# A change to a kernel

A Trainium2 kernel in Tile for eight cores. Each change is traced through the code before it is run; then its result is given, and at the end why.

## The inputs

From the reference program:

~~~python
D_MODEL = 1024
BATCH = 1
SEQ = 1024
DEPTH = 1
N_BRANCH = 3
A_WIDTH = D_MODEL
A_GROUPS = 4
A_CHUNK = 128
B_HEADS = 8
B_HEAD_DIM = 64
B_WIDTH = B_HEADS * B_HEAD_DIM
Q_BLOCK = 128
C_HEADS = 8
C_HEAD_DIM = 64
C_WIDTH = C_HEADS * C_HEAD_DIM
C_DECAY_LORA = 64
C_AAA_LORA = 64
C_MV_LORA = 32
C_GATE_LORA = 128
C_GN_EPS = 64e-5
D_FF = ((8 * D_MODEL // 3 + 255) // 256) * 256
A_COLS = 2 * A_WIDTH
B_COLS = 3 * B_WIDTH + B_HEADS
C_COLS = 3 * C_WIDTH + C_DECAY_LORA + C_AAA_LORA + C_GATE_LORA
G_COLS = N_BRANCH * D_MODEL
IN_COLS = A_COLS + B_COLS + C_COLS + G_COLS
IN_SPLITS = (A_COLS, A_COLS + B_COLS, A_COLS + B_COLS + C_COLS)
B_SPLITS = (B_WIDTH, 2 * B_WIDTH, 3 * B_WIDTH)
C_SPLITS = (C_WIDTH, 2 * C_WIDTH, 3 * C_WIDTH, 3 * C_WIDTH + C_DECAY_LORA,
            3 * C_WIDTH + C_DECAY_LORA + C_AAA_LORA)
NORM_EPS = 1e-6
LN_EPS = 1e-5
kernel_name = 'hybrid_gated_gmlp_fox_rwkv7'
_first_inputs = setup_float32
_narrow_inputs = setup_float32
~~~

The reference program's inputs, by name, type and shape, before any split over the cores:

~~~text
x: bfloat16 [1, 1024, 1024]
norm_mix: bfloat16 [1, 1024]
w_in: bfloat16 [1, 1024, 8456]
gate_bias: bfloat16 [1, 3, 1024]
a_ln_g: bfloat16 [1, 1024]
a_ln_b: bfloat16 [1, 1024]
a_w_s: bfloat16 [1, 4, 128, 128]
a_b_s: bfloat16 [1, 4, 128]
b_f_bias: bfloat16 [1, 8]
c_mu: bfloat16 [1, 1792]
c_w0: bfloat16 [1, 512]
c_w_up: bfloat16 [1, 64, 512]
c_a0: bfloat16 [1, 512]
c_a_up: bfloat16 [1, 64, 512]
c_g_up: bfloat16 [1, 128, 512]
c_k_k: bfloat16 [1, 512]
c_k_a: bfloat16 [1, 512]
c_r_k: bfloat16 [1, 8, 64]
c_lnx_g: bfloat16 [1, 512]
c_lnx_b: bfloat16 [1, 512]
c_v0: bfloat16 [0, 512]
c_v_down: bfloat16 [0, 512, 32]
c_v_up: bfloat16 [0, 32, 512]
p_a: bfloat16 [1, 1024, 1024]
p_b: bfloat16 [1, 512, 1024]
p_c: bfloat16 [1, 512, 1024]
w_out: bfloat16 [1, 1024, 1024]
norm_ffn: bfloat16 [1, 1024]
w_gate_up: bfloat16 [1, 1024, 5632]
w_down: bfloat16 [1, 2816, 1024]
norm_final: bfloat16 [1024]
~~~

## The kernel

This version passes the check below. Parts that the changes do not touch are left out, as marked.

~~~python
import contextlib
import numpy as np
import ml_dtypes
import concourse.bass as bass
from concourse import mybir
from concourse.libnrt import PhysicalAddress, get_dma_mask_from_physical, logical_to_physical_core_id
BF = mybir.dt.bfloat16
F32 = mybir.dt.float32
AF = mybir.ActivationFunctionType
ALU = mybir.AluOpType
AX = ("core_a", "core_b", "hbm")
GRP = [list(range(8))]
B0, C0, G0 = 2048, 3592, 5384
EM05 = 0.6065306597126334
def input_shard_spec():
    d1 = (None, AX)
    return {
        "c_w0": d1, "c_a0": d1, "c_k_k": d1, "c_k_a": d1, "c_lnx_g": d1, "c_lnx_b": d1,
        "c_r_k": (None, AX, None), "b_f_bias": d1,
        "c_w_up": (None, None, AX), "c_a_up": (None, None, AX), "c_g_up": (None, None, AX),
    }
def _tables():
# ... lines 23 to 25 left out
    q = np.arange(128)
    cols = {}
    cols["ident"] = np.eye(128)
    cols["bones"] = (q[:, None] // 64 == q[None, :] // 64)
    cols["cen"] = np.eye(128) - (q[:, None] // 64 == q[None, :] // 64) / 64.0
    cols["ones"] = np.ones((128, 128))
    cols["identh"] = (s == t)
    cols["mbc"] = np.concatenate([(s < t), (s <= t)], axis=1)
    cols["mbcn"] = -0.5 * np.concatenate([(s < t), (s <= t)], axis=1)
    cols["ml1"] = -0.5 * ((s // 2 == t // 2) & (s % 2 == 1) & (t % 2 == 0))
    for l in range(6):
        n = 1 << l
        cols["mt%d" % l] = ((t // n) % 2 == 1) & (s // (2 * n) == t // (2 * n)) & ((s // n) % 2 == 0)
    cols["mneg"] = np.where(q[None, :] > q[:, None], -1e30, 0.0)
    cols["mup"] = (q[:, None] <= q[None, :])
    off, arrs, o = {}, [], 0
    for k, v in cols.items():
        v = np.asarray(v, dtype=np.float32)
        off[k] = (o, v.shape[1])
# ... lines 45 to 47 left out
def kernel(tc, ins, outs):
    nc = tc.nc
    V, S, G, T, DQ = nc.vector, nc.scalar, nc.gpsimd, nc.tensor, nc.sync
    tab, off = _tables()
    tabd = nc.inline_tensor(tab, name="ctab")
    NOSYNC = mybir.DependencyInfo(mybir.DependencyClass.NoSync, mybir.DependencyReason.DATA)
    SYNC = mybir.DependencyInfo(mybir.DependencyClass.Sync, mybir.DependencyReason.DATA)
    def act(out, in_, f, **kw):
        return S.activation(out, in_, f, **kw)
    def after(a, b):
        tc.add_manual_dep(a.ins, b.ins.name, NOSYNC, reason="table order")
    with contextlib.ExitStack() as es:
        cp = es.enter_context(tc.sbuf_pool(name="cp", bufs=1))
        pl = es.enter_context(tc.sbuf_pool(name="pl", bufs=1, side="right"))
        ps = es.enter_context(tc.psum_pool(name="ps", bufs=1))
# ... lines 63 to 67 left out
        def bank(dt=F32, tag="cr"):
            return ps.tile([128, 512 if dt == F32 else 1024], dt, tag=tag, name=tag, bufs={"cr": 3, "sb": 2, "nt": 3}[tag])
        def fbank(dt=F32):
            return bank(dt, "nt")
        def nbank(dt=F32):
            return bank(dt, "nt")
        def warm(n, tag="nt"):
            p = bank(F32, tag)
            for _ in range(n):
                T.matmul(p[:], C[:, 0:128], C[:, 0:512], start=True, stop=True)
        C = cp.tile([128, tab.shape[1]], BF, name="ctab_s")
        def cst(k):
            o, n = off[k]
            return C[:, o:o + n]
        def t1(n, w=512, dt=BF, tag=None, **kw):
            return p1.tile([128, w], dt, name=n, tag=tag or n, **kw)
        xo = cp.tile([128, 1024], BF, name="xo")
        rx_u = cp.tile([128, 8, 128], BF, name="rx_u")
        rx_v = cp.tile([128, 8, 128], BF, name="rx_v")
        rx_g = cp.tile([128, 8, 384], BF, name="rx_g")
        rx_yb = cp.tile([128, 8, 64], BF, name="rx_yb")
        rx_yc = cp.tile([64, 8, 128], BF, name="rx_yc")
        asT = cp.tile([128, 512], BF, name="asT")
        vec = cp.tile([128, 40], F32, name="vec")
        vom = cp.tile([128, 40], F32, name="vom")
        vhf = cp.tile([128, 40], F32, name="vhf")
        sc = cp.tile([128, 8], F32, name="sc")
        up = cp.tile([128, 8, 128], BF, name="up")
        vp = cp.tile([128, 8, 128], BF, name="vp")
        gp = cp.tile([128, 8, 384], BF, name="gp", tag="gp")
        payb = cp.tile([128, 8, 64], BF, name="payb")
        payc = cp.tile([64, 1024], BF, name="payc")
        xT = p0.tile([128, 8, 1024], BF, name="xT")
        WL = pl.tile([128, 8, 576], BF, name="WL", tag="gh")
        W5, Wlo = WL[:, :, 0:320], WL[:, :, 320:576]
        WU = p0.tile([128, 8, 706], BF, name="WU")
        wup = p1.tile([128, 64], BF, name="wup")
        gupw = p1.tile([128, 64], BF, name="gupw")
        stg = p1.tile([40, 128], BF, name="stg")
        fbt = p1.tile([128, 1], BF, name="fbt")
        fb32 = p1.tile([128, 1], F32, name="fb32")
        bsr = p1.tile([1, 512], BF, name="bsr")
# ... lines 110 to 112 left out
        stga = p1.tile([10, 128], BF, name="stga")
# ... lines 114 to 117 left out
        for i in range(8):
            xin.append(p1.tile([128, 1024], BF, tag=xtags[i % 5], name="xin"))
# ... lines 120 to 124 left out
        after(DQ.dma_start(out=Wlo, in_=win[:, :, C0 + 1536:C0 + 1792]), xl)
        for j, o in enumerate((C0 + 512, C0, C0 + 1024, B0, B0 + 512)):
            DQ.dma_start(out=W5[:, :, j * 64:(j + 1) * 64], in_=win[:, :, bass.ds(pid * 64 + o, 64)])
            if j == 1:
# ... lines 129 to 143 left out
        V.memset(sc[:, 4:5], 1.0)
        eps6, epsg, kkb, mhalf, one1 = (sc[:, i:i + 1] for i in range(5))
        def rpow(dst, src, eps):
            G.tensor_scalar(out=dst, in0=src, scalar1=eps, scalar2=None, op0=ALU.add)
            G.tensor_tensor(out=dst, in0=dst, in1=mhalf, op=ALU.pow)
        for j, k in enumerate(("c_k_k", "c_w0", "c_a0", "c_k_a", "c_lnx_g", "c_lnx_b")):
            G.dma_start(out=stg[j:1 + j, :].rearrange("o (a j) -> o a j", a=2), in_=ins[k][0:1, None, :].to_broadcast([1, 2, 64]))
        G.dma_start(out=stg[6:7, :].rearrange("o (a j) -> o a j", a=2), in_=ins["c_r_k"][0][0:1, None, :].to_broadcast([1, 2, 64]))
        G.dma_start(out=stg[13:21, :], in_=ins["norm_ffn"][0].rearrange("(k p) -> k p", p=128))
        G.dma_start(out=fbt[:], in_=ins["b_f_bias"][0:1, :].to_broadcast([128, 1]))
        G.dma_start(out=bsr[:], in_=ins["a_b_s"][0].rearrange("g t -> (g t)")[None, :])
        gm = cp.tile([128, 8], F32, name="gm")
        vn_ = ["kk", "w0", "a0", "ka", "lxg", "lxb", "rk", "mur", "muk", "muv"]
        ix = {n: 10 + i for i, n in enumerate(vn_)}
        def vc(n, t=vec):
            return t[:, ix[n]:ix[n] + 1]
        gffn = vec[:, 23:31]
        def sl(h):
            return slice(64 * h, 64 * h + 64)
        def cs(g):
            return slice(64 * g, 64 * g + 64)
        def v3(t, b=64):
            return t[:].rearrange("p (a b) -> p a b", b=b)
        xoT = p0.tile([128, 8, 128], BF, name="xoT")
        ssx = cp.tile([128, 24], F32, name="ssx")
# ... lines 169 to 172 left out
        e3 = p1.tile([128, 8, 65], BF, name="e3")
        G.memset(e3[:, :, 0:1], 1.0)
        wm = p1.tile([128, 512], BF, name="wm", tag="vnat")
        V.memset(wm[:], 0.0)
        xh = {}
        def sq_a(i):
            j = p1.tile([128, 1024], BF, tag="prT", name="sqa", bufs=2)
            act(j[:], xs[i][:], AF.Square, accum_out=ssx[:, i:i + 1])
        def sq_v(i):
            j = p1.tile([128, 1024], BF, tag="pr", name="sqv", bufs=2)
            V.scalar_tensor_tensor(out=j[:], in0=xs[i][:], scalar=1.0, in1=xs[i][:], op0=ALU.mult, op1=ALU.mult, accum_out=ssx[:, i:i + 1])
        def rstd(a, b):
            act(ssx[:, 9 + a:9 + b], ssx[:, a:b], AF.Ln, bias=eps6)
            act(ssx[:, 9 + a:9 + b], ssx[:, 9 + a:9 + b], AF.Exp, scale=-0.5)
        def scale(i, e=None):
            xh[i] = p1.tile([128, 1024], BF, tag="F%d" % (i % 4 + 1), name="xh")
            (e or V).tensor_scalar(out=xh[i][:], in0=xs[i][:], scalar1=ssx[:, 9 + i:10 + i], scalar2=None, op0=ALU.mult)
        pts = {}
        def trans(i, h, c):
            if h not in pts:
                pts[h] = [bank(BF, "sb"), bank(BF, "sb"), nbank(BF), nbank(BF)] if h == 0 else [bank(BF), bank(BF), bank(BF), fbank(BF)]
            for k in range(8):
                o = (k % 2) * 512 + c * 128
                T.transpose(pts[h][k // 2][:, o:o + 128], xh[i][:, k * 128:(k + 1) * 128], idt)
        def evac(h, k, e):
            src = pts[h][k // 2][:, (k % 2) * 512:(k % 2) * 512 + 512]
            dst = xT[:, k, h * 512:h * 512 + 512]
            if e == "a":
                act(dst, src, AF.Copy, scale=gm[:, k:k + 1])
            else:
                V.tensor_scalar(out=dst, in0=src, scalar1=gm[:, k:k + 1], scalar2=None, op0=ALU.mult)
        def hs_mm(j):
            p = bank()
            for k in range(8):
                for h in range(2):
                    T.matmul(p[sl(h), :], W5[:, k, j * 64:(j + 1) * 64], xT[:, k, h * 512:h * 512 + 512], start=(k == 0), stop=(k == 7))
            return p
        def hs_a(t, p, mu):
            act(t[:], p[:], AF.Copy, scale=vc(mu, vom))
        def hs_v(t, p, mu):
            V.scalar_tensor_tensor(out=t[:, 1:512], in0=p[:, 0:511], scalar=vc(mu), in1=t[:, 1:512], op0=ALU.mult, op1=ALU.add)
            V.scalar_tensor_tensor(out=t[64:128, 0:1], in0=p[0:64, 511:512], scalar=vc(mu)[0:64, :], in1=t[64:128, 0:1], op0=ALU.mult, op1=ALU.add)
        kT, rT, vT = t1("kT"), t1("rT"), t1("vT")
        kks, kkr, kkT = t1("kks"), t1("kkr"), t1("kkT")
        kn8 = p1.tile([128, 8], F32, name="kn8")
        rn8 = p1.tile([128, 8], BF, name="rn8")
# ... lines 219 to 221 left out
        eL = p1.tile([128, 8], F32, name="eL")
        fn = p1.tile([128, 8], F32, name="fn")
        fw = p1.tile([128, 40], F32, name="fw")
        fx = p1.tile([128, 8], F32, name="fx")
        kfb = p1.tile([128, 1], F32, name="kfb")
        ar = p1.tile([128, 8, 128], BF, name="ar", tag="ar")
        bT, kaT, kp, kf, bpos = t1("bT"), t1("kaT"), t1("kp"), t1("kf"), t1("bpos")
        lop = p1.tile([128, 2, 129], BF, name="lop")
        lall = p1.tile([128, 8, 258], BF, name="lall", tag="lall")
        qa = p1.tile([128, 1024], BF, name="qa")
        ka = p1.tile([128, 1024], BF, name="ka")
# ... lines 233 to 235 left out
        mupf = p1.tile([128, 256], F32, name="mupf")
        G.memset(mupf[:, 128:256], 1.0)
        BL = [p1.tile([128, 8, 64], BF, name="BL%d" % l) for l in range(1, 6)]
        idh = cst("identh")
        HG = [(h, g) for g in range(8) for h in range(2)]
        bmat = p1.tile([128, 8, 128], BF, name="bmat", tag="bmat")
        kmat = p1.tile([128, 8, 128], BF, name="kmat", tag="kmat")
        R1 = p1.tile([128, 8, 128], BF, name="R1", tag="R1")
        nat = {n: p1.tile([128, 8, 64], BF, name="nat" + n) for n in ("b", "k", "v")}
        bulk = []
        held = []
        def ld_bulk(out, in_):
            d = DQ.dma_start(out=out, in_=in_)
            prev = bulk[0] if len(bulk) < 4 else bulk[-3]
            tc.add_manual_dep(d.ins, prev.ins.name, SYNC, reason="few loads in flight")
            if held:
                tc.add_manual_dep(d.ins, held[0].ins.name, SYNC, reason="the exchange goes first")
            bulk.append(d)
        def a2a(dst, src):
            with tc.collective(replica_groups=GRP, shared_outs=[dst], sems=1) as cc:
                (recv,) = cc.sems
                cc.remote_dma_broadcast_einops(dst, src, remote_sem=recv, rearrange="R p S f -> S p R f")
                cc.wait_inc(recv, 16, acquire=[dst])
        def send(cc, sm, dst, src):
            cc.remote_dma_broadcast_einops(dst, src, remote_sem=sm, rearrange="R p S f -> S p R f")
            cc.wait_inc(sm, 16, acquire=[dst])
        def m4(n):
            return cst(n)[:, None, :].to_broadcast([128, 4, 128])
        def mh(n):
            return cst(n)[:, None, :].to_broadcast([128, 4, 64])
        def cA(s):
            return slice(256 * s, 256 * s + 256)
        def gA(s):
            return slice(4 * s, 4 * s + 4)
        ET = mybir.EngineType
        wgu = ins["w_gate_up"][0].rearrange("(k p) n -> p k n", p=128)
        gus = {}
        def load_half(t, j, s_, w):
            for k in range(0, 8, 4):
                ld_bulk(t[:, k:k + 4, 0:w], wgu[:, k:k + 4, 2816 * s_ + j * 512:2816 * s_ + j * 512 + w])
        def load_halves(pool, tag, hs_):
            w = 512 if hs_[0][0] < 5 else 256
            t = pool.tile([128, 8, len(hs_), w], BF, name="gu", tag=tag)
            for i, (j, s_) in enumerate(hs_):
                load_half(t[:, :, i, :], j, s_, w)
                gus[j, s_] = t[:, :, i, :]
# ... lines 282 to 284 left out
        def fill(us):
            while us > 0 and (side or main):
                turn[0] ^= 1
                q = side if side and (turn[0] or not main) else main
                try:
                    us -= next(q[0])
                except StopIteration:
                    q.pop(0)
        def drain(g):
            while g in side or g in main:
                q = side if g in side else main
                if q is main and side:
                    fill(0.01)
                    continue
                try:
                    next(q[0])
                except StopIteration:
                    q.pop(0)
        def natural():
            todo = []
            acc = [0.0]
            def tick(c):
                acc[0] += c
                if acc[0] > 0.36:
                    acc[0] = 0.0
                    if todo:
                        todo.pop(0)[1]()
                return c
            def flush(j):
                while todo and todo[0][0] <= j:
                    todo.pop(0)[1]()
            def gelu(j, dst, p, n, *extra):
                sqt = p1.tile([128, 4, 128], BF, name="gsq", bufs=2)
                tht = p1.tile([128, 4, 128], BF, name="gth", bufs=2)
                sq, th = sqt[:, 0:n, :], tht[:, 0:n, :]
                todo.append((j, lambda: act(sq, p, AF.Square, scale=0.044715 ** 0.5)))
                todo.append((j, lambda: [V.scalar_tensor_tensor(out=sq, in0=sq, scalar=1.0, in1=p, op0=ALU.add, op1=ALU.mult)] + [e() for e in extra]))
                todo.append((j, lambda: act(th, sq, AF.Tanh, scale=(2.0 / np.pi) ** 0.5)))
                todo.append((j, lambda: V.scalar_tensor_tensor(out=dst, in0=th, scalar=1.0, in1=p, op0=ALU.add, op1=ALU.mult)))
            j = 0
            for h in range(2):
                hs = slice(h * 512, h * 512 + 512)
                p = nbank()
                for k in range(8):
                    T.matmul(p[:], W5[:, k, 192:320], xT[:, k, hs], start=(k == 0), stop=(k == 7))
                    yield tick(0.264)
                def ev(p=p, hs=hs):
                    act(qa[0:64, hs], p[0:64, :], AF.Copy, scale=0.125)
                    act(ka[0:64, hs], p[64:128, :], AF.Copy)
                todo.append((j, ev))
                j += 1
            def ug(b, part=3):
                nonlocal j
                for h in range(2):
                    if not (part >> h) & 1:
                        continue
                    hs = slice(h * 512, h * 512 + 512)
                    flush(j - 3)
                    p = nbank()
                    for k in range(8):
                        T.matmul(p[:], WU[:, k, b * 128:(b + 1) * 128], xT[:, k, hs], start=(k == 0), stop=(k == 7))
                        yield tick(0.264)
                    if b == 0:
                        gelu(j, up[:, 4 * h:4 * h + 4, :], v3(p, 128), 4)
                        if h == 1:
                            todo.append((j, lambda: a2a(rx_u[:], up[:])))
                    else:
                        todo.append((j, lambda b=b, h=h, p=p: act(gp[:, 4 * h:4 * h + 4, (b - 1) * 128:b * 128], v3(p, 128), AF.Tanh, scale=0.5, bias=vhf[:, 19 + b:20 + b])))
                    j += 1
            yield from ug(1)
            vnat = p1.tile([128, 8, 64], BF, name="vnat", tag="vnat")
            box2.append(vnat)
            for q in range(4):
                flush(j - 3)
                p = nbank()
                pq = p[:, 0:386].rearrange("p (a b) -> p a b", b=193)
                for i in range(2):
# ... lines 362 to 365 left out
                gelu(j, vp[:, 2 * q:2 * q + 2, :], pq[:, :, 0:128], 2,
                     lambda q=q, pq=pq: act(vnat[:, q * 2:q * 2 + 2, :], pq[:, :, 128:192], AF.Copy),
                     lambda q=q, pq=pq: V.tensor_scalar(out=fn[:, 2 * q:2 * q + 2], in0=pq[:, :, 192], scalar1=fb32[:], scalar2=None, op0=ALU.add))
                if q == 3:
# ... lines 370 to 375 left out
        def natural2():
# ... lines 377 to 383 left out
            vn = late["vn"] = p1.tile([128, 1024], BF, name="vn", tag="F3")
# ... lines 385 to 403 left out
        def forget():
            act(mupf[:, 0:128], cst("mup"), AF.Copy)
            yield 0.3
            V.scalar_tensor_tensor(out=fw[:, 8:16], in0=fn[:], scalar=0.0, in1=fw[:, 0:8], op0=ALU.min, op1=ALU.subtract)
# ... lines 408 to 412 left out
            c3n = p1.tile([128, 8, 4], BF, name="c3n")
# ... lines 414 to 420 left out
            for h in range(2):
# ... lines 422 to 424 left out
                yield 0.3
                act(ka[64:67, h * 512:h * 512 + 512], p[64:67, :], AF.Copy)
        def attention():
            sts, prs, pbs, prTs, pos, ptps = {}, {}, {}, {}, {}, {}
            vnat = box2[0]
            for i in range(12):
# ... lines 431 to 433 left out
                if i < 8:
                    nk = (i + 1) * 128
                    st = p1.tile([128, 8], F32, name="st", bufs=6)
                    sts[i] = st
                    pbs[i] = []
                    for b in range((nk + 511) // 512):
                        w = min(512, nk - b * 512)
                        p = bank(F32, "cr" if i % 2 and i > 4 else "sb")
                        lastb = (b + 1) * 512 >= nk
                        T.matmul(p[:, 0:w], qa[0:67, i * 128:(i + 1) * 128], ka[0:67, b * 512:b * 512 + w], start=True, stop=not lastb)
# ... lines 444 to 446 left out
                        yield 0.264
                    for b, (p, w) in enumerate(pbs[i]):
                        V.tensor_reduce(out=st[:, b:b + 1], in_=p[:, 0:w], axis=mybir.AxisListType.X, op=ALU.max, negate=True)
                    if len(pbs[i]) == 2:
# ... lines 451 to 457 left out
                if 0 <= i - 1 < 8:
                    pr = p1.tile([128, 1024], BF, name="pr", bufs=2)
                    prs[i - 1] = pr
                    for b, (p, w) in enumerate(pbs.pop(i - 1)):
                        act(pr[:, b * 512:b * 512 + w], p[:, 0:w], AF.Exp, bias=sts[i - 1][:, 0:1], accum_out=sts[i - 1][:, 3 + b:4 + b])
                if 0 <= i - 2 < 8:
                    sj = sts[i - 2]
# ... lines 465 to 467 left out
                if 0 <= j - 1 < 8:
                    lastp.append(act(payb[:, j - 1, :], pos.pop(j - 1)[:, 0:64], AF.Copy, scale=sts.pop(j - 1)[:, 5:6]))
                if 0 <= i - 2 < 8:
                    prT = p1.tile([128, 1024], BF, name="prT", bufs=2)
                    prTs[i - 2] = prT
                    if i == 9:
                        act(prT[:, 0:512], ptp[:, 0:512], AF.Copy)
                        V.tensor_copy(prT[:, 512:1024], ptp[:, 512:1024])
                    elif i % 3 and i < 7:
                        act(prT[:, 0:(i - 1) * 128], ptp[:, 0:(i - 1) * 128], AF.Copy)
                    else:
                        V.tensor_copy(prT[:, 0:(i - 1) * 128], ptp[:, 0:(i - 1) * 128])
                yield 0.264
                if 0 <= j < 8:
                    po = bank() if j > 3 else fbank()
                    prT = prTs.pop(j)
                    for b in range(j + 1):
# ... lines 485 to 500 left out
        V.tensor_scalar(out=vom[:, 8:10], in0=vec[:, 8:10], scalar1=-1.0, scalar2=1.0, op0=ALU.mult, op1=ALU.add)
        V.tensor_scalar(out=gm[:], in0=vec[:, 0:8], scalar1=32.0, scalar2=None, op0=ALU.mult)
# ... lines 503 to 505 left out
        rstd(0, 2)
        scale(0)
        scale(1)
        trans(0, 0, 0)
        trans(1, 0, 1)
        sq_a(3)
        rstd(2, 4)
        scale(2)
        scale(3)
        trans(2, 0, 2)
        trans(3, 0, 3)
# ... lines 517 to 524 left out
        sq_v(7)
        scale(4)
        scale(5)
        scale(6)
        pt = bank(BF, "sb")
        for k in range(8):
# ... lines 531 to 539 left out
        V.tensor_tensor(out=xoT[:], in0=pt[:].rearrange("p (a b) -> p a b", b=128), in1=gm[:, :, None].to_broadcast([128, 8, 128]), op=ALU.mult)
        scale(7)
        scale(8)
        pl_ = bank(F32, "sb")
        for i in range(2):
# ... lines 545 to 561 left out
        for k in range(8):
            evac(1, k, "a" if k % 2 else "v")
        S.preload_act_table_set("exp_and_others")
        V.tensor_copy(vec[:, 10:31], pv[:, 0:21])
        V.tensor_scalar(out=vom[:, 10:31], in0=vec[:, 10:31], scalar1=-1.0, scalar2=1.0, op0=ALU.mult, op1=ALU.add)
        V.tensor_scalar(out=vhf[:, 10:31], in0=vec[:, 10:31], scalar1=0.5, scalar2=None, op0=ALU.mult)
        V.tensor_copy(fb32[:], fbt[:])
        V.tensor_scalar(out=kfb[:], in0=vc("ka", vhf), scalar1=-1.0, scalar2=1.0, op0=ALU.mult, op1=ALU.add)
        bst = cp.tile([128, 2, 6], F32, name="bst")
        rv = rx_v[:].rearrange("p a b -> p (a b)")
        mv = cp.tile([128, 4], F32, name="mv")
# ... lines 573 to 575 left out
        def branch(br, yt, w, nk):
            if br == 0:
                late["mrg"] = p1.tile([128, 8, 128], BF, name="mrg", tag="R1")
            mrg = late["mrg"]
            for n in range(2):
                p = nbank()
                for i in range(4):
                    m = n * 4 + i
# ... lines 584 to 587 left out
                gsl = gt[:, br * 8 + n * 4:br * 8 + n * 4 + 4, :]
                ns = slice(n * 4, n * 4 + 4)
                if br == 0:
                    V.scalar_tensor_tensor(out=mrg[:, ns, :], in0=gsl, scalar=1.0, in1=v3(p, 128), op0=ALU.add, op1=ALU.mult)
                else:
                    tmpm = p1.tile([128, 4, 128], BF, name="tmpm", tag="TT", bufs=2)
                    V.scalar_tensor_tensor(out=tmpm[:], in0=gsl, scalar=1.0, in1=v3(p, 128), op0=ALU.add, op1=ALU.mult)
                    V.tensor_tensor(out=(mrg if br == 2 else rowt[1])[:, ns, :], in0=mrg[:, ns, :], in1=tmpm[:], op=ALU.add)
        def row_a1():
            vn = late["vn"]
            yaT = cp.tile([128, 8, 128], BF, name="yaT", tag="up")
            for b in range(2):
                p = nbank()
                T.matmul(p[:], cst("ones")[0:1, :], bsr[:, b * 256:b * 256 + 256].rearrange("p (g t) -> p g t", t=128)[:, :, None, :].to_broadcast([1, 2, 2, 128]), start=True, stop=False)
                yield 0.27
                for i in range(4):
                    k = b * 4 + i
                    gs = slice((k // 2) * 128, (k // 2) * 128 + 128)
                    T.matmul(p[:, i * 128:(i + 1) * 128], vn[:, k * 128:(k + 1) * 128], asT[:, gs], start=False, stop=(i == 3))
                    if i % 2:
# ... lines 608 to 611 left out
        def row_a():
            yaT = rowt[0]
            for n, c in enumerate(branch(0, yaT, pa_w, 8)):
                yield c
                if n == 8:
                    ycT = p1.tile([128, 4, 128], BF, name="ycT", tag="X", bufs=2)
                    ycb.append(ycT)
                    V.tensor_copy(ycT[0:64, :, :], rx_yc[:, 0::2, :])
                    act(ycT[64:128, :, :], rx_yc[:, 1::2, :], AF.Copy)
        def row_b():
            yield from branch(2, ycb[0], pbc_w[:, 4:8, :], 4)
            rowt.append(cp.tile([128, 8, 128], BF, name="mT", tag="vp"))
        pk_ = hs_mm(0)
        hs_a(kT, pk_, "muk")
        bulk.append(V.tensor_tensor(out=la4[:, 1:8, :, 0], in0=la4[:, 1:8, :, 0], in1=la4[:, 0:7, :, 128], op=ALU.add))
# ... lines 627 to 629 left out
        tc.add_manual_dep(tr_.ins, bulk[0].ins.name, SYNC, reason="few loads in flight")
        pa_w = pl.tile([128, 8, 1024], BF, name="pa_w", tag="wa")
        pbc_w = pl.tile([128, 8, 1024], BF, name="pbc_w", tag="wbc")
        wo_w = pl.tile([128, 8, 1024], BF, name="wo_w", tag="wo")
# ... lines 634 to 636 left out
        lng = cp.tile([128, 1024], BF, name="lng")
        lnb = cp.tile([128, 1024], BF, name="lnb")
        nfin = cp.tile([128, 1024], BF, name="nfin")
        ld_bulk(lng[:], ins["a_ln_g"][0:1, :].to_broadcast([128, 1024]))
        ld_bulk(lnb[:], ins["a_ln_b"][0:1, :].to_broadcast([128, 1024]))
        ld_bulk(nfin[:], ins["norm_final"][None, :].to_broadcast([128, 1024]))
        pr_ = hs_mm(1)
        l1v = lall[:].rearrange("p (h s q) c -> p h s q c", h=2, s=2)[:, :, :, :, 0:128]
# ... lines 645 to 652 left out
        V.tensor_scalar(out=kkr[:], in0=kT[:], scalar1=vc("kk"), scalar2=None, op0=ALU.mult)
        V.tensor_tensor(out=kks[:], in0=kkr[:], in1=kkr[:], op=ALU.mult)
# ... lines 655 to 658 left out
        for s in range(2):
            act(ld[:, cA(s)], pw[:, cA(s)], AF.Tanh, scale=0.5, bias=vc("w0", vhf))
        act(ath[:], pa_[:], AF.Tanh, scale=0.5, bias=vc("a0", vhf))
        hs_a(rT, pr_, "mur")
        act(kf[:], ath[:], AF.Identity, scale=vc("ka", vhf), bias=kfb[:])
        V.tensor_scalar(out=ld[:, cA(0)], in0=ld[:, cA(0)], scalar1=-0.5 * EM05, scalar2=-0.5 * EM05, op0=ALU.mult, op1=ALU.add)
        V.tensor_scalar(out=kn8[:], in0=pkt[:, 0:8], scalar1=1e-24, scalar2=None, op0=ALU.max)
        for s in range(2):
            G.tensor_tensor(out=rn8[:, 4 * s:4 * s + 4], in0=kn8[:, 4 * s:4 * s + 4], in1=mhalf.to_broadcast([128, 4]), op=ALU.pow)
            for c in (2 * s, 2 * s + 1):
                for h in range(2):
# ... lines 670 to 672 left out
        for s in range(2):
            if s == 1:
                V.tensor_scalar(out=ld[:, cA(s)], in0=ld[:, cA(s)], scalar1=-0.5 * EM05, scalar2=-0.5 * EM05, op0=ALU.mult, op1=ALU.add)
            V.tensor_tensor_scan(cc_[:, cA(s)], smask[:, cA(s)], ld[:, cA(s)], 0.0, op0=ALU.mult, op1=ALU.add)
            act(e2[:, cA(s)], cc_[:, cA(s)], AF.Exp, scale=-1.0)
            act(e3[:, gA(s), 1:65], v3(cc_)[:, gA(s)], AF.Exp)
        hs_v(rT, pr_, "mur")
        act(eL[:], v3(cc_)[:, :, 63], AF.Exp)
        G.tensor_tensor(out=kp[:], in0=kT[:], in1=kf[:], op=ALU.mult)
# ... lines 682 to 690 left out
        def chunkmm(lt, dst, mask, s):
            p = bank()
            for g in range(4):
                for h in range(2):
                    T.matmul(p[sl(h), g * 128:(g + 1) * 128], lt[sl(h), cs(s * 4 + g)], ar[sl(h), s * 4 + g, :], start=True, stop=True)
            V.tensor_tensor(out=dst[:, gA(s), :], in0=v3(p, 128), in1=m4(mask), op=ALU.mult)
        TT = p1.tile([128, 8, 64], BF, tag="TT", name="TT", bufs=2)
        Tm = p1.tile([128, 8, 64], BF, tag="Tm", name="Tm", bufs=2)
# ... lines 699 to 713 left out
        def rside():
            l2t = p1.tile([128, 8, 128], BF, name="l2t", tag="F4")
            box.append(l2t)
            act(l2t[:], l2, AF.Tanh, scale=0.5)
            V.tensor_tensor(out=kaT[:], in0=kp[:], in1=e2[:], op=ALU.mult)
            hs_v(vT, pv_, "muv")
            for s_ in (1,):
                for (src, dst, sc_) in ((lambda h, g: ar[sl(h), g, 0:64], R1[:, :, 0:64], 1.0), (lambda h, g: bT[sl(h), cs(g)], nat["b"][:], -0.5)):
# ... lines 722 to 724 left out
                    yield 0.27
                    act(dst, p[:, 0:512].rearrange("p (a b) -> p a b", b=64), AF.Copy, scale=sc_)
            vcT = t1("vcT", tag="vcT")
            pvc = bank(F32, "sb")
            T.matmul(pvc[:], cst("cen"), vT[:], start=True, stop=True)
            yield 0.27
            act(vcT[:], pvc[:], AF.Copy)
            yield 0.1
            for s in range(2):
# ... lines 734 to 739 left out
            for (src, dst) in ((vcT, nat["v"]), (kaT, nat["k"])):
# ... lines 741 to 743 left out
                yield 0.27
                act(dst[:], p[:, 0:512].rearrange("p (a b) -> p a b", b=64), AF.Copy)
            p = bank(F32, "sb")
            for h, g in HG:
                T.matmul(p[sl(h), cs(g)], kmat[sl(h), g, 0:64], nat["v"][sl(h), g, :], start=True, stop=True)
            yield 0.27
            act(R1[:, :, 64:128], v3(p), AF.Copy)
        def rside2():
            rkk = t1("rkk", tag="kks")
# ... lines 753 to 767 left out
            box.append(gT)
            act(gT[:], pg[:], AF.Copy)
            yield 0.27
            yield 0.27
# ... lines 772 to 778 left out
        def half_mm(dst, lf, rf, q, first):
            for g in range(4):
                for h in range(2):
                    gg = q * 4 + g
                    T.matmul(dst[sl(h), cs(g)], lf[sl(h), gg, :], rf[sl(h), gg, :], start=first, stop=first or g == 3)
        def evq(q, dst, src):
            if q == 0:
                V.tensor_copy(dst, src)
            else:
                act(dst, src, AF.Copy)
        def pq4(p):
            return p[:, 0:256].rearrange("p (a b) -> p a b", b=64)
        for l in range(5):
            if l == 4:
# ... lines 793 to 796 left out
                act(fw[:, 0:8], fn[:], AF.Abs)
                act(fw[:, 0:8], fw[:, 0:8], AF.Exp, scale=-1.0)
                act(fw[:, 0:8], fw[:, 0:8], AF.Ln, bias=one1)
                S.preload_act_table_set("exp_and_others")
            X = p1.tile([128, 8, 64], BF, tag="X", name="X", bufs=2)
            TTn = p1.tile([128, 8, 64], BF, tag="TT", name="TT", bufs=2)
            Tn = p1.tile([128, 8, 64], BF, tag="Tm", name="Tm", bufs=2) if l < 4 else None
            for q in range(2):
# ... lines 805 to 807 left out
                half_mm(pX, BL[l], Tm, q, False)
                evq(q if l < 4 else 0, X[:, gA(q), :], pq4(pX))
            fill(1.5)
            if l < 4:
# ... lines 812 to 815 left out
            for q in range(2):
                pT = bank()
                half_mm(pT, X, TT, q, True)
                evq(q if l < 4 else 0, TTn[:, gA(q), :], pq4(pT))
            fill(1.5)
            TT, Tm = TTn, Tn
# ... lines 822 to 824 left out
        WZ = p1.tile([128, 8, 128], BF, name="WZ", tag="WZ")
# ... lines 826 to 832 left out
        MT = p1.tile([128, 8, 64], BF, name="MT", tag="ath")
        QT = p1.tile([128, 8, 64], BF, name="QT", tag="kkT")
        Nx = p1.tile([128, 8, 128], F32, name="Nx", tag="lall")
        St = p1.tile([128, 8, 128], BF, name="St", tag="F1")
        Se = p1.tile([128, 64], BF, name="Se")
# ... lines 838 to 841 left out
        for h, g in HG:
            T.matmul(pM[sl(h), cs(g)], WZ[sl(h), g, 0:64], nat["b"][sl(h), g, :], start=False, stop=(g == 7))
        act(MT[:], v3(pM), AF.Copy)
        for i, (h, g) in enumerate(HG):
            T.matmul(pN[sl(h), cs(g)], nat["k"][sl(h), g, :], nat["v"][sl(h), g, :], start=(i < 2), stop=False)
        for h, g in HG:
            T.matmul(pN[sl(h), cs(g)], nat["b"][sl(h), g, :], WZ[sl(h), g, 64:128], start=False, stop=(g == 7))
        V.tensor_tensor(out=Nx[:, :, 0:64], in0=v3(pN), in1=eL[:, :, None].to_broadcast([128, 8, 64]), op=ALU.mult)
# ... lines 850 to 853 left out
        for h, g in HG:
            T.matmul(pQ[sl(h), cs(g)], WZ[sl(h), g, 0:64], bmat[sl(h), g, 64:128], start=False, stop=(g == 7))
        act(QT[:], v3(pQ), AF.Copy)
        py = bank()
        for g in range(8):
# ... lines 859 to 862 left out
            if g < 7:
                V.scalar_tensor_tensor(out=St[:, g + 1, :], in0=p[:, 0:128], scalar=eL[:, g:g + 1], in1=Nx[:, g, :], op0=ALU.mult, op1=ALU.add)
            else:
                V.scalar_tensor_tensor(out=Se[64:128, :], in0=p[0:64, 0:64], scalar=eL[0:64, g:g + 1], in1=Nx[0:64, g, 0:64], op0=ALU.mult, op1=ALU.add)
            if g == 0:
                for i, (h, g_) in enumerate(HG):
                    T.matmul(py[sl(h), cs(g_)], nat["v"][sl(h), g_, :], kmat[sl(h), g_, 64:128], start=(i < 2), stop=False)
            elif g == 1:
                for i, (h, g_) in enumerate(HG):
                    T.matmul(py[sl(h), cs(g_)], WZ[sl(h), g_, 64:128], bmat[sl(h), g_, 64:128], start=False, stop=False)
            for h in range(2):
# ... lines 874 to 880 left out
        Zt = t1("Zt", tag="vcT")
        act(Zt[64:128, :], pz[64:128, :], AF.Copy)
        drain(rst2)
        fill(0.8)
        T.matmul(py[64:128, :], Se[64:128, :], Zt[64:128, :], start=False, stop=True)
        gT = box[1]
        ysq = t1("ysq", tag="kks")
        act(ysq[:], py[:], AF.Square)
        fill(0.8)
        pvt, pvv = bank(), bank()
        for c in range(4):
            T.matmul(pvt[:, 2 * c:2 * c + 2], ysq[:, c * 128:(c + 1) * 128], cst("bones")[:, 0::64], start=True, stop=True)
        yr8 = p1.tile([128, 8], BF, name="yr8")
        V.tensor_scalar(out=kn8[:], in0=pvt[:, 0:8], scalar1=1.0 / 64, scalar2=64e-5, op0=ALU.mult, op1=ALU.add)
        yd = t1("yd", tag="kf")
        V.tensor_tensor(out=yd[:], in0=py[:], in1=gT[:], op=ALU.mult)
        fill(1.0)
        for s in range(2):
            G.tensor_tensor(out=yr8[:, 4 * s:4 * s + 4], in0=kn8[:, 4 * s:4 * s + 4], in1=mhalf.to_broadcast([128, 4]), op=ALU.pow)
            for c in (2 * s, 2 * s + 1):
                for h in range(2):
                    T.matmul(pvv[sl(h), c * 128:(c + 1) * 128], yr8[:, 2 * c + h:2 * c + h + 1].to_broadcast([128, 64]), idt, start=True, stop=True)
            fill(1.0)
        normed.append(1)
        V.tensor_tensor(out=yd[:], in0=yd[:], in1=pvv[:], op=ALU.mult)
        for h in range(2):
            V.tensor_tensor(out=payc[:, h * 512:h * 512 + 512], in0=yd[sl(h), :], in1=bon[sl(h), :], op=ALU.add)
        ycr.append(1)
        ra, rb = row_a(), row_b()
        main += [ra, rb]
        while side:
            fill(0.01)
        send(ccs[0], ccs[0].sems[2], rx_yb[:], payb[:])
        last_cc.close()
        held.append(lastp[-1])
        S.preload_act_table_set("silu_and_others")
        drain(ra)
        ybT = p1.tile([128, 4, 128], BF, name="ybT", tag="X", bufs=2)
        ptb = nbank(BF)
        for k in range(4):
            T.transpose(ptb[:, k * 128:(k + 1) * 128], rx_yb[:, 2 * k:2 * k + 2, :].rearrange("p a b -> p (a b)"), idt)
        act(ybT[:].rearrange("p a b -> p (a b)"), ptb[:, 0:512], AF.Copy)
        drain(rb)
        while side or main:
            fill(0.01)
        load_halves(gup[0], "g2", [(2, 0)])
        load_halves(pl, "wa", [(2, 1), (3, 0)])
        held.clear()
        gup = gup[0]
        for _ in branch(1, ybT, pbc_w[:, 0:4, :], 4):
            pass
        mT = rowt[1]
        s1.close()
        p2 = es.enter_context(tc.sbuf_pool(name="p2", bufs=1, reuse_waits="tile"))
        wd = p2.tile([128, 22, 1024], BF, name="wd")
        wdv = ins["w_down"][0].rearrange("(k p) n -> p k n", p=128)
        def load_wd(a, b):
            for k in range(a, b, 2):
                ld_bulk(wd[:, k:min(k + 2, b), :], wdv[:, k:min(k + 2, b), :])
        load_wd(0, 8)
        load_halves(pl, "wbc", [(3, 1), (4, 0)])
        x1 = p2.tile([128, 1024], F32, name="x1")
        ssq = p2.tile([128, 8], F32, name="ssq")
        junk = p2.tile([128, 1024], BF, name="junk")
        h2 = p2.tile([128, 1024], BF, name="h2")
        h2g = p2.tile([128, 8, 128], BF, name="h2g")
        h2T = p2.tile([128, 8, 128], BF, name="h2T")
        rhl = p2.tile([128, 2], BF, name="rhl")
        rB = p2.tile([128, 128], F32, name="rB")
        pws = []
        for n in range(2):
            ns = slice(n * 512, n * 512 + 512)
            p = bank()
            pws.append(p)
            for k in range(8):
                T.matmul(p[:], mT[:, k, :], wo_w[:, k, ns], start=(k == 0), stop=(k == 7))
            if n == 0:
                V.scalar_tensor_tensor(out=x1[:, ns], in0=p[:], scalar=0.5, in1=xo[:, ns], op0=ALU.mult, op1=ALU.add)
                act(h2[:, ns], x1[:, ns], AF.Copy)
                act(junk[:, ns], x1[:, ns], AF.Square, accum_out=ssq[:, 0:1])
                V.tensor_scalar(out=ssq[:, 0:1], in0=ssq[:, 0:1], scalar1=1024e-6, scalar2=None, op0=ALU.add)
        load_halves(pl, "wo", [(4, 1)])
        load_halves(pl, "gh", [(5, 0), (5, 1)])
        load_wd(8, 22)
        pt0, pt1 = bank(BF), nbank(BF)
        for k in range(4):
            T.transpose(pt0[:, k * 128:(k + 1) * 128], h2[:, k * 128:(k + 1) * 128], idt)
        warm(4)
        for q in range(2):
            qs = slice(512 + 256 * q, 768 + 256 * q)
            V.scalar_tensor_tensor(out=x1[:, qs], in0=pws[1][:, 256 * q:256 * q + 256], scalar=0.5, in1=xo[:, qs], op0=ALU.mult, op1=ALU.add)
            act(h2[:, qs], x1[:, qs], AF.Copy)
            for k in (4 + 2 * q, 5 + 2 * q):
                T.transpose(pt1[:, (k - 4) * 128:(k - 3) * 128], h2[:, k * 128:(k + 1) * 128], idt)
        V.tensor_tensor(out=h2g[:, 0:4, :], in0=pt0[:, 0:512].rearrange("p (a b) -> p a b", b=128),
                        in1=gffn[:, 0:4, None].to_broadcast([128, 4, 128]), op=ALU.mult)
        V.tensor_tensor(out=h2g[:, 4:6, :], in0=pt1[:, 0:256].rearrange("p (a b) -> p a b", b=128),
                        in1=gffn[:, 4:6, None].to_broadcast([128, 2, 128]), op=ALU.mult)
        for k in (6, 7):
            act(h2g[:, k, :], pt1[:, (k - 4) * 128:(k - 3) * 128], AF.Copy, scale=gffn[:, k:k + 1])
        act(junk[:, 512:1024], x1[:, 512:1024], AF.Square, accum_out=ssq[:, 1:2])
        V.tensor_scalar(out=ssq[:, 2:3], in0=ssq[:, 0:1], scalar1=ssq[:, 1:2], scalar2=1.0 / 1024, op0=ALU.add, op1=ALU.mult)
        G.tensor_tensor(out=ssq[:, 3:4], in0=ssq[:, 2:3], in1=mhalf, op=ALU.pow)
        V.tensor_copy(rhl[:, 0:1], ssq[:, 3:4])
        V.tensor_tensor(out=rhl[:, 1:2], in0=ssq[:, 3:4], in1=rhl[:, 0:1], op=ALU.subtract)
        aT = cp.tile([128, 22, 128], BF, name="aT", tag="gp")
        for j in range(6):
            if j == 4:
                every = pl.tile([128, 8, 1024], BF, name="every", tag="wa")
                G.memset(every[:, 1:8, :], 0.0)
            nb = 4 if j < 5 else 2
            w = nb * 128
            pg_, pu_ = bank(), bank()
            hx = h2T if j else h2g
            for (pp, s_) in ((pg_, 0), (pu_, 1)):
                if j < 2:
                    for q in range(2):
                        for i in range(nb):
                            for k in range(4 * q, 4 * q + 4):
                                T.matmul(pp[:, i * 128:(i + 1) * 128], gus[j, s_][:, k, i * 128:(i + 1) * 128], hx[:, k, :], start=(i == k == 0), stop=(k == 7 and i == 3))
                        if j == 0 and s_ == 1 and q == 0:
                            pr_B = nbank()
                            for i in range(2):
                                T.matmul(pr_B[:, 0:128], rhl[:, i:i + 1].to_broadcast([128, 128]), idt, start=(i == 0), stop=(i == 1))
                            act(rB[:], pr_B[:, 0:128], AF.Copy)
                            rb = rB[:, None, :].to_broadcast([128, 4, 128])
                            for z in range(2):
                                V.tensor_tensor(out=h2T[:, 4 * z:4 * z + 4, :], in0=h2g[:, 4 * z:4 * z + 4, :], in1=rb, op=ALU.mult)
                    continue
                for i in range(nb):
                    for k in range(8):
                        T.matmul(pp[:, i * 128:(i + 1) * 128], gus[j, s_][:, k, i * 128:(i + 1) * 128], hx[:, k, :], start=(k == 0), stop=(k == 7))
            sg = p2.tile([128, 512], BF, tag="sg", name="sg", bufs=2)
            if j == 0:
                tg = p2.tile([128, 4, 128], BF, name="tg")
                V.tensor_tensor(out=tg[:], in0=v3(pg_, 128), in1=rb, op=ALU.mult)
                act(sg[:], tg[:].rearrange("p a b -> p (a b)"), AF.Silu)
                V.tensor_tensor(out=tg[:], in0=v3(pu_, 128), in1=rb, op=ALU.mult)
                V.tensor_tensor(out=aT[:, 0:4, :], in0=tg[:], in1=v3(sg, 128), op=ALU.mult)
                continue
            act(sg[:, 0:w], pg_[:, 0:w], AF.Silu)
            V.tensor_tensor(out=aT[:, j * 4:j * 4 + nb, :], in0=pu_[:, 0:w].rearrange("p (a b) -> p a b", b=128),
                            in1=sg[:, 0:w].rearrange("p (a b) -> p a b", b=128), op=ALU.mult)
        pd = [bank(), bank()]
        for n in range(2):
            ns = slice(n * 512, n * 512 + 512)
            for k in range(22):
                T.matmul(pd[n][:], aT[:, k, :], wd[:, k, ns], start=(k == 0), stop=(k == 21))
            for q in range(1 if n == 0 else 2):
                qs = slice(0, 512) if n == 0 else slice(512 + 256 * q, 768 + 256 * q)
                V.tensor_tensor(out=x1[:, qs], in0=pd[n][:, qs.start - 512 * n:qs.stop - 512 * n], in1=x1[:, qs], op=ALU.add)
                act(junk[:, qs], x1[:, qs], AF.Square, accum_out=ssq[:, 4 + n + q:5 + n + q])
            if n == 0:
                V.tensor_scalar(out=ssq[:, 4:5], in0=ssq[:, 4:5], scalar1=1024e-6, scalar2=None, op0=ALU.add)
                V.tensor_tensor(out=x1[:, ns], in0=x1[:, ns], in1=nfin[:, ns], op=ALU.mult)
        V.tensor_tensor(out=ssq[:, 4:5], in0=ssq[:, 4:5], in1=ssq[:, 5:6], op=ALU.add)
        V.tensor_scalar(out=ssq[:, 4:5], in0=ssq[:, 4:5], scalar1=ssq[:, 6:7], scalar2=1.0 / 1024, op0=ALU.add, op1=ALU.mult)
        G.tensor_tensor(out=ssq[:, 7:8], in0=ssq[:, 4:5], in1=mhalf, op=ALU.pow)
        V.tensor_tensor(out=x1[:, 512:1024], in0=x1[:, 512:1024], in1=nfin[:, 512:1024], op=ALU.mult)
        ob = p2.tile([128, 1024], BF, name="ob")
        act(ob[:, 512:1024], x1[:, 512:1024], AF.Copy, scale=ssq[:, 7:8])
        V.tensor_scalar(out=ob[:, 0:512], in0=x1[:, 0:512], scalar1=ssq[:, 7:8], scalar2=None, op0=ALU.mult)
        ov = outs[0][0].rearrange("(r p) f -> p r f", p=128)
        with tc.collective(replica_groups=GRP, shared_outs=[every[:]], sems=7) as cc:
            for arm in tc.SwitchCoreId([ET.Pool]):
                me = arm.logical % 8
                def place(r):
                    phys = logical_to_physical_core_id(arm.logical - me + r, arm.node_id_4, trn_type="TRN2")
                    return PhysicalAddress.from_phys(phys, node_id=arm.node_id_4)
                root = place(0)
                if me:
                    cc.remote_dma(every[:, me, :], ob[:], remote_sem=cc.sems[me - 1], pid=root.pnc, routing_id=root.rid,
                                  dma_engine_mask=get_dma_mask_from_physical(arm.pa.phys, root.phys))
                else:
                    cc.wait_entry_barrier(synchronizes=[every[:]])
                    for q in range(1, 8):
                        n_ = bin(get_dma_mask_from_physical(place(q).phys, root.phys)).count("1")
                        cc.wait_inc(cc.sems[q - 1], n_, acquire=[every[:, q, :]])
        DQ.dma_start(out=ov[:, 0, :], in_=ob[:])
        for q in (1, 2, 4, 5, 6, 3, 7):
            DQ.dma_start(out=ov[:, q, :], in_=every[:, q, :])
~~~

## The check

Each version is built for the chip and then run in the instruction-level simulator with its race detector on. The run must end, and the outputs must be finite and agree with the reference within bounds. A version can fail by a data race, a semaphore race, a deadlock, NaN or inf, wrong values, a read of memory that it has not written, or a refusal by the build. The simulator fills memory that was never written with NaN and refuses most reads of bytes that still belong to an earlier tile. Tile gives a tile its slot at its first write; tiles of one tag take their slots in the order in which the code first writes them, while other ready work may be reordered; a deadlock over slots is found when the kernel is built. The race detector takes semaphore waits and drains, with what follows from them, as order. Queue order serves between TensorE's matmuls and transposes, except in the row-tile case below; on another engine it does not order a compute instruction's write after an earlier compute instruction's read, whatever the distance. It also counts as data races, when nothing orders them, two engines on one PSUM bank and 32-partition quadrant, reads included; two matmuls from different row tiles of one tiling mode into one bank and quadrant; and two Pool instructions in which different Q7 cores both read or both write the same 16 partitions, the cores being counted from each operand's start partition. A wait on an engine's compute instruction covers its earlier compute instructions. Most reads of SBUF or PSUM bytes last written under another tensor's name are refused, padding included.

## Change 1, to the kernel above

~~~diff
--- before.py
+++ after.py
@@ -1021,25 +1021,31 @@
             act(sg[:, 0:w], pg_[:, 0:w], AF.Silu)
             V.tensor_tensor(out=aT[:, j * 4:j * 4 + nb, :], in0=pu_[:, 0:w].rearrange("p (a b) -> p a b", b=128),
                             in1=sg[:, 0:w].rearrange("p (a b) -> p a b", b=128), op=ALU.mult)
-        pd = [bank(), bank()]
-        for n in range(2):
-            ns = slice(n * 512, n * 512 + 512)
-            for k in range(22):
-                T.matmul(pd[n][:], aT[:, k, :], wd[:, k, ns], start=(k == 0), stop=(k == 21))
-            for q in range(1 if n == 0 else 2):
-                qs = slice(0, 512) if n == 0 else slice(512 + 256 * q, 768 + 256 * q)
-                V.tensor_tensor(out=x1[:, qs], in0=pd[n][:, qs.start - 512 * n:qs.stop - 512 * n], in1=x1[:, qs], op=ALU.add)
-                act(junk[:, qs], x1[:, qs], AF.Square, accum_out=ssq[:, 4 + n + q:5 + n + q])
-            if n == 0:
-                V.tensor_scalar(out=ssq[:, 4:5], in0=ssq[:, 4:5], scalar1=1024e-6, scalar2=None, op0=ALU.add)
-                V.tensor_tensor(out=x1[:, ns], in0=x1[:, ns], in1=nfin[:, ns], op=ALU.mult)
-        V.tensor_tensor(out=ssq[:, 4:5], in0=ssq[:, 4:5], in1=ssq[:, 5:6], op=ALU.add)
-        V.tensor_scalar(out=ssq[:, 4:5], in0=ssq[:, 4:5], scalar1=ssq[:, 6:7], scalar2=1.0 / 1024, op0=ALU.add, op1=ALU.mult)
-        G.tensor_tensor(out=ssq[:, 7:8], in0=ssq[:, 4:5], in1=mhalf, op=ALU.pow)
-        V.tensor_tensor(out=x1[:, 512:1024], in0=x1[:, 512:1024], in1=nfin[:, 512:1024], op=ALU.mult)
+        pd = [bank(), bank(), nbank(), nbank()]
+        cols = ((0, 512), (512, 768), (768, 896), (896, 1024))
+        def down(i, a, b):
+            lo, hi = cols[i]
+            for k in range(a, b):
+                T.matmul(pd[i][:, 0:hi - lo], aT[:, k, :], wd[:, k, lo:hi], start=(k == 0), stop=(k == 21))
+        down(0, 0, 18)
+        for i in range(1, 4):
+            down(i, 0, 8)
+        for i, (lo, hi) in enumerate(cols):
+            ns = slice(lo, hi)
+            down(i, 8 if i else 18, 22)
+            V.tensor_tensor(out=x1[:, ns], in0=pd[i][:, 0:hi - lo], in1=x1[:, ns], op=ALU.add)
+            act(junk[:, ns], x1[:, ns], AF.Square, accum_out=ssq[:, 3 + i:4 + i])
+            if i == 0:
+                V.tensor_scalar(out=ssq[:, 3:4], in0=ssq[:, 3:4], scalar1=1024e-6, scalar2=None, op0=ALU.add)
+            elif i < 3:
+                V.tensor_tensor(out=ssq[:, 3:4], in0=ssq[:, 3:4], in1=ssq[:, 3 + i:4 + i], op=ALU.add)
+            else:
+                V.tensor_scalar(out=ssq[:, 0:1], in0=ssq[:, 3:4], scalar1=ssq[:, 6:7], scalar2=1.0 / 1024, op0=ALU.add, op1=ALU.mult)
+                G.tensor_tensor(out=ssq[:, 7:8], in0=ssq[:, 0:1], in1=mhalf, op=ALU.pow)
+            V.tensor_tensor(out=x1[:, ns], in0=x1[:, ns], in1=nfin[:, ns], op=ALU.mult)
         ob = p2.tile([128, 1024], BF, name="ob")
-        act(ob[:, 512:1024], x1[:, 512:1024], AF.Copy, scale=ssq[:, 7:8])
-        V.tensor_scalar(out=ob[:, 0:512], in0=x1[:, 0:512], scalar1=ssq[:, 7:8], scalar2=None, op0=ALU.mult)
+        act(ob[:, 640:1024], x1[:, 640:1024], AF.Copy, scale=ssq[:, 7:8])
+        V.tensor_scalar(out=ob[:, 0:640], in0=x1[:, 0:640], scalar1=ssq[:, 7:8], scalar2=None, op0=ALU.mult)
         ov = outs[0][0].rearrange("(r p) f -> p r f", p=128)
         with tc.collective(replica_groups=GRP, shared_outs=[every[:]], sems=7) as cc:
             for arm in tc.SwitchCoreId([ET.Pool]):
~~~

### Trace

1. The diff has one place in the tail, listed in order.
 - `pd` grows from two "cr" tiles to two "cr" and two "nt" tiles.
 - `cols` splits the 1024 output columns into 512, 256, 128 and 128. `down(i, a, b)` issues matmuls for k in [a, b) into `pd[i]` from `aT` and `wd`.
 - The k loop is cut: bank 0 runs 0 to 17, banks 1 to 3 run 0 to 7, then each is finished in turn.
 - Evacuation into `x1`, squares into `junk`, and sums in `ssq` use columns 3 to 6, then 0 and 7.
 - The `nfin` multiply runs once per piece.
 - The `ob` split moves from 512 to 640.
 - No semaphore, SBUF tile, pool tag or DMA is added.

2. PSUM space. `bank` gives "cr" 3 slots, "sb" 2 and "nt" 3, which is 8 banks. `pd` asks for two of "cr" and two of "nt", both within their counts. The tile shape is [128, 512] F32, one whole bank each, so the four accumulators sit in four banks. The space limit is untouched.

3. Can the slots form a cycle? The last "cr" tiles before `pd` are, in first-write order, pg4, pu4, pg5, pu5. pd[0] is first written by `down(0, 0, 18)` and pd[1] by `down(1, 0, 8)`, which agrees with the list order. With three slots, pg5 takes the slot of pu3, pu5 that of pg4, pd[0] that of pu4, and pd[1] that of pg5. pu4 is released by the j=4 product into `aT`, and pg5 by `act(sg[:, 0:w], pg_[:, 0:w], AF.Silu)`. Neither reader needs anything from `pd`.
 For "nt", the last users are the `warm(4)` tile, pt1 and `pr_B`. The warm tile is never read and ends with its matmuls; pt1 ends with the `h2g` reads; `pr_B` ends with the copy to `rB`, which is made at j=0. pd[2] and pd[3] come after these, and nothing in those readers depends on the tail. No cycle is formed.

4. Does the early start on the tensor queue wait for something behind it? `down(0, 0, 18)` reads `aT` chunks 0 to 17. Chunks 0 to 15 come from j=0 to 3, and 16 and 17 from j=4, which writes 16 to 19. Chunks 20 and 21 come from j=5, whose matmuls are already issued in front in program order. `wd` rows 0 to 7 come from `load_wd(0, 8)` and 8 to 21 from `load_wd(8, 22)`, both traced earlier. Their chain through `bulk[-3]` refers only to earlier loads. No wait points forward, so no hang arises here.

5. k coverage. i=0: 0..17 then `down(0, 18, 22)`, giving 18..21; 22 steps. i=1: 0..7 then 8..21; 22 steps. i=3, the last, is the same. `start=(k == 0)` falls once per bank in the first call and `stop=(k == 21)` once in the second. Each product is `aT[:, k, :]` against `wd[:, k, lo:hi]`, so the column results are those of the removed loop.

6. Four groups are open at once. Could one start clear another's written bits? The Trainium skill states that a first matmul clears the 2 KiB bank it writes, over the quadrants it writes, and only that bank. The groups occupy different banks, so pd[0]'s sum over 0 to 17 survives the starts of pd[1], pd[2] and pd[3]. Within each bank the later matmuls add only on columns that the start matmul set: 0:512, 0:256, 0:128 and 0:128.

7. Are unwritten PSUM columns read? The evacuation reads `pd[i][:, 0:hi - lo]`, exactly the written width. For i=2 it is 128 columns against `x1[:, 768:896]`; for i=3, 128 against 896:1024. Shapes agree and nothing stale is read. There is one PSUM input per VectorE instruction, the other being `x1` in SBUF, which is legal.

8. Bank conflict: while VectorE reads pd[0], TensorE runs `down(1, 8, 22)` in another bank. The read of pd[i] follows that tile's k=21 matmul by a tracked dependency, and no matmul writes pd[i] afterwards. All matmuls use the full 128 rows, so different row tiles do not occur.

9. Column 3 of `ssq` had a previous life: `G.tensor_tensor(out=ssq[:, 3:4], ...)` wrote the FFN scale, and `V.tensor_copy(rhl[:, 0:1], ...)` and the subtract read it. Does the new `accum_out=ssq[:, 3:4]` overwrite before those reads, or add to the old value? The tile's access history orders this write behind both reads. The reads also precede `rB`, `h2T` and all later `aT` chunks in the data chain, so the matmuls cannot finish before them. As for adding, the Trainium skill describes the accumulator as the engine's own, summing the instruction's results along the free dimension, and the removed code wrote never-initialised columns 4 to 6 this way, which addition to whatever those bytes held would have spoiled. The column is replaced.

10. The sum by hand. i=0: col3 = S0, then col3 += 1024e-6. i=1: col4 = S1, col3 += col4. i=2: col5 = S2, col3 += col5. i=3: col6 = S3, col0 = (col3 + col6) / 1024. That equals the mean of squares plus 1e-6, NORM_EPS. All four pieces enter once. col7 = col0 ** `mhalf`, on GpSimd in SBUF. Column 0's old value was last read when col2 was formed, before `rhl`; its rewrite is tracked. `ssq` has 8 columns, and the highest slice is 7:8.

11. Order inside a piece: add into `x1[:, ns]`, Square of `x1[:, ns]` on ScalarE, then the in-place multiply by `nfin` on VectorE. The square is traced before the multiply, so the multiply waits for that read as a write after read. The normaliser therefore uses unscaled values. Could the multiply be dropped for some piece? It stands outside the if/elif, so it runs for all four, covering 0:512, 512:768, 768:896 and 896:1024. `nfin` is loaded over all 1024 columns.

12. VectorE neighbours on column 3 are dependent read-modify-writes. The Trainium skill warns that the pipeline drain does not protect a same-engine read after write; Tile records these overlapping accesses and emits the needed waits. Scalar operands such as `ssq[:, 6:7]` are F32 [128, 1], and the outputs are F32, so no low-precision accumulation appears.

13. `ob`: ScalarE writes 640:1024 and VectorE 0:640, disjoint and together complete. Columns 512:640 come from the i=1 piece of `x1`; 640:768 go to ScalarE from the same piece. Both read after the multiplies and after col7. The remote send and the DMA still follow both writers of `ob`.

14. Names: `ns`, `cols`, `down` and `pd` are local to the tail. The generators using `nbank` were drained by `while side or main`, so no deferred body runs after this redefinition.

15. Weighing: the riskiest new access is the accumulator write to `ssq[:, 3:4]`, closed by the tracked reads into `rhl` and by the overwrite seen in step 9. The second is interleaving four groups, closed by one bank per group. No fault has been found on the printed lines, so the forecast is that the version passes.

Verdict before the run: it passes the check (chance of passing: 92 in 100).

### Result

The version passed the check.

## Why change 1 passed

A near version deadlocked:

~~~text
concourse.bass_interp.DeadlockException: Deadlock detected!
Tile cr_2469 (needed by I-2504, InstMatmult from kernel.py::1029) is waiting for a slot of tag 'cr' (without tag= or offset=, a tile's tag is its name) of pool 'ps' (bufs=3); all of that tag's slots are held by cr_2466, cr_2467, cr_2468.
If the tiles on a line above must be live at the same time, raise bufs= for their tag or give some of them another tag.
Core 0, ins I-2505, InstMatmult from kernel.py::1029 deadlocked waiting for instruction I-2504, InstMatmult from kernel.py::1029 to start in instruction I-2505
[cut]
~~~

From that version to this one:

~~~diff
--- before.py
+++ after.py
@@ -1022,5 +1022,5 @@
             V.tensor_tensor(out=aT[:, j * 4:j * 4 + nb, :], in0=pu_[:, 0:w].rearrange("p (a b) -> p a b", b=128),
                             in1=sg[:, 0:w].rearrange("p (a b) -> p a b", b=128), op=ALU.mult)
-        pd = [bank() for _ in range(4)]
+        pd = [bank(), bank(), nbank(), nbank()]
         cols = ((0, 512), (512, 768), (768, 896), (896, 1024))
         def down(i, a, b):
~~~

Each accumulator in `pd` stays live from its first matmul until its evacuation, and the new order opens all four before any is evacuated. `down(0, 0, 18)` and three calls `down(i, 0, 8)` come before `down(0, 18, 22)`, and only after that call does the `tensor_tensor` into `x1` release pd[0].

The line that keeps this right is `pd = [bank(), bank(), nbank(), nbank()]`: two tiles of "cr" and two of "nt", each tag having 3 slots by `{"cr": 3, "sb": 2, "nt": 3}`. The earlier holders, such as pu4, pg5 and the `warm(4)` tile, are released without anything from `pd`.

The near version differs only in `[bank() for _ in range(4)]`. The message says that cr_2469 waits for a "cr" slot while cr_2466, cr_2467 and cr_2468 hold all three. By the diff's line numbers, line 1029 is the `T.matmul` in `down`, so cr_2469 is a tile of `pd`. The four names are consecutive, and the holders before `pd` are released without it, so the three holders are pd[0] to pd[2] and the waiting tile is pd[3]. I-2504 is then pd[3]'s first matmul; pd[0] is freed only after matmuls that follow it on TensorE, whose order `tc.manual_schedule` fixes in this kernel, so neither can move.

The deciding rule comes from code and message: tiles of one tag live at once may not exceed its `bufs`.

The trace in hindsight. The forecast was right. One step is inexact, without effect on the forecast: step 14 has every generator that uses `nbank` drained by `while side or main`, but `branch(1, ...)` uses it too and is run out later by its own `for` loop, still before `pd`; and `ns` is not new to the tail, since the `wo_w` loop sets it earlier in the same function. Steps 2 and 3 decided it: step 3 listed the "cr" order pg4, pu4, pg5, pu5, pd[0], pd[1], traced three slots back (pd[0] to pu4, pd[1] to pg5), and found that no earlier holder's release needs `pd`. Step 2 counted 3 + 2 + 3 = 8 banks and two tiles per tag. Recounted, step 5's 18 + 4 and 8 + 14 both give 22. Step 6 says that four groups are open at once, but the trace did not tie this to the slot count by saying that no tile of `pd` is released before all four are first written, which the near version exposes. The pass settles, for the simulator, the doubts on reusing `ssq[:, 3:4]` and on interleaving the groups; nothing was run on a chip.

To carry over. When a change starts several PSUM accumulators before evacuating the first, count the tiles live at once per tag against its `bufs`, and check whether a slot's release needs matmuls queued behind the one waiting for it.
